# A change to a kernel

A Trainium2 kernel in Tile. Each change is traced through the code before it is run; then its result is given, and at the end why.

## The inputs

From the reference program:

~~~python
D_MODEL = 1024
BATCH = 1
SEQ = 256
DEPTH = 1
ML_HEADS = 4
ML_HEAD_DIM = 256
ML_W = ML_HEADS * ML_HEAD_DIM
ML_CHUNK = 64
SC_W = D_MODEL
CONV_K = 3
SB_HEADS = 16
SB_HEAD_DIM = 64
SB_W = SB_HEADS * SB_HEAD_DIM
SB_BLOCK = 128
N_BRANCH = 3
D_FF = 4 * D_MODEL
EPS = 1e-6
SPLIT_SIZES = (ML_W, ML_W, ML_W, ML_W, ML_HEADS, ML_HEADS,
               SC_W, SC_W, SC_W,
               SB_W, SB_W, SB_W,
               D_MODEL, D_MODEL, D_MODEL)
N_IN = sum(SPLIT_SIZES)
LRU_WIDTH = D_MODEL // 4
LRU_BLOCKS = 4
LRU_BLOCK_W = LRU_WIDTH // LRU_BLOCKS
LRU_CONV = 4
LRU_C = 8.0
GLA_HEADS = 4
GLA_DV = (D_MODEL // 4) // GLA_HEADS
GLA_DK = GLA_DV // 2
GLA_GATE_RANK = 16
GLA_TAU = 16.0
GLA_CHUNK = 64
MOBA_HEADS = 8
MOBA_DH = (D_MODEL // 2) // MOBA_HEADS
MOBA_BLOCK = 256
MOBA_TOPK = 3
MOBA_Q_CHUNK = 128
REL_BUCKETS = 32
REL_MAX_DIST = 128
D_FF_2 = -(-8 * D_MODEL // (3 * 256)) * 256
GLA_QK_W = GLA_HEADS * GLA_DK
GLA_V_W = GLA_HEADS * GLA_DV
RMS_EPS = 1e-6
def setup_inputs(seed=0):
    out = dict(first_inputs(seed))
    for name, value in second_inputs(seed + 1).items():
        if name != "x":
            out[name + "_2"] = value
    return out
def setup_inputs(seed=0):
    import zlib
    import numpy as np
    out = dict(_drawn_inputs(seed))
    spreads = {}
    factors = {'ml_norm_g': 4.042,
     'post_mix_norm_2': 3.472,
     'pre_ffn_norm_2': 3.398,
     'post_ffn_norm_2': 17.692,
     'lru_conv_b_2': 2.773,
     'lru_ba_2': 64.0,
     'lru_bx_2': 58.444,
     'gla_gate_b_2': 8.0,
     'gla_norm_2': 5.184,
     'rel_bias_2': 2.998}
    for name, (base, spread) in spreads.items():
        noise = np.random.default_rng([zlib.crc32(name.encode()), seed]).standard_normal(out[name].shape)
        drawn = base * np.exp(spread * noise) if base else spread * noise
        out[name] = __import__('jax').numpy.asarray(drawn.astype(out[name].dtype))
    for name, factor in factors.items():
        out[name] = (out[name] * factor).astype(out[name].dtype)
    return out
~~~

## The kernel

This version passes the check below. Parts that the changes do not touch are left out, as marked.

~~~python
import math
from contextlib import ExitStack
import numpy as np
import concourse.bass as bass
import concourse.tile as tile
from concourse import mybir
from concourse._compat import with_exitstack
F32 = mybir.dt.float32
F32R = mybir.dt.float32r
BF16 = mybir.dt.bfloat16
AF = mybir.ActivationFunctionType
ALU = mybir.AluOpType
AX = mybir.AxisListType
P = 128
S = 256
D = 1024
KD = 8
EPS = 1e-6
NEG = -1.0e30
ML_H, SB_H, MB_H, GL_H = 4, 16, 8, 4
RAW_BUFS, HI_BUFS, LO_BUFS, ACT_BUFS, T4_BUFS, T6_BUFS = 3, 4, 4, 10, 8, 3
LO_CUT, HI_CUT = 2, 2
_COLS = (("norm_mix", "norm_mix_g"), ("conv_w", "conv_w"), ("lru_conv_w", "lru_conv_w_2"),
# ... lines 24 to 29 stand in the diff
def _constants():
    c = np.zeros((P, C_W), np.float32)
    i = np.arange(P)
    c[:, C_ID:C_ID + P] = np.eye(P)
    c[:, C_MS:C_MS + P] = np.where(i[None, :] < i[:, None], 0.0, NEG)
    c[:, C_MS + P] = -NEG
    c[:, C_MC:C_MC + P] = np.where(i[:, None] <= i[None, :], 0.0, NEG)
    c[:, C_GM:C_GM + P] = (i[:, None] <= i[None, :]) & (i[:, None] // 64 == i[None, :] // 64)
    c[:, C_BD:C_BD + 256] = i[:, None] // 32 == np.arange(256)[None, :] // 64
    for h in range(4):
        c[h, C_SEL + h * P:C_SEL + (h + 1) * P] = -1.0
    for j in range(384):
        n = 256 - j
        if n < 0:
            c[:8, C_NG + j] = NEG
            continue
        if n < 16:
            b = n
        else:
# ... lines 49 to 54 stand in the diff
    V, SC, PE, GP = nc.vector, nc.scalar, nc.tensor, nc.gpsimd
    const = ctx.enter_context(tc.tile_pool(name="const", bufs=1))
    wraw = ctx.enter_context(tc.tile_pool(name="wraw", bufs=RAW_BUFS))
    wlo = ctx.enter_context(tc.tile_pool(name="wlo", bufs=LO_BUFS))
    whi = ctx.enter_context(tc.tile_pool(name="whi", bufs=HI_BUFS))
    act = ctx.enter_context(tc.tile_pool(name="act", bufs=1))
    tmp = ctx.enter_context(tc.tile_pool(name="tmp", bufs=1))
# ... lines 62 to 68 left out
    def big(dt=F32, name="a"):
        return raw_big(dt, name)[:, 0:KD * S].rearrange("p (k s) -> p k s", k=KD)
# ... lines 71 to 74 left out
    def t4(dt=F32, name="t", n=512):
        nact[0] += 1
        return tmp.tile([P, 520], dt, tag="t4", bufs=T4_BUFS, name=f"{name}{nact[0]}")[:, 0:n]
    def t6(dt=F32, name="t"):
        nact[0] += 1
        return tmp.tile([P, 2, 386], dt, tag="t6", bufs=T6_BUFS, name=f"{name}{nact[0]}")
    def small(shape, name, dt=F32):
        return sm.tile(shape, dt, tag="s_" + name, name=name)
    def mmbank():
        return psum.tile([P, 512], F32, tag="mm", bufs=4, name="mmb")
    def auxbank():
        return psum.tile([P, 2, 512], F32, tag="aux", bufs=2, name="auxb")
    def pair(ap):
        return ap.rearrange("p (j s) -> p j s", j=2)
    def dump(name, ap):
        if dbg is not None and name in dbg:
            nc.sync.dma_start(dbg[name], ap)
    def dump2(name, hi, lo):
        if dbg is not None and name in dbg:
            dd = big(F32, "dd")
            V.tensor_add(dd, hi.bitcast(F32), lo.bitcast(F32))
            nc.sync.dma_start(dbg[name], dd)
    def bcast(dst, src, n):
        nc.sync.dma_start(dst, bass.AP(tensor=src.tensor, offset=src.offset, ap=[[0, P], [1, n]]))
        return dst
    xin = A["x"][0]
    cols = const.tile([P, NCOL], F32, name="cols")
    nc.sync.dma_start(cols, A["cols"])
    xT = big(F32, "xT")
    xg = big(F32R, "xgh"), big(F32R, "xgl")
    x0v = tokview(big(F32, "x0"))
    neghalf = const.tile([P, 4], F32, name="neghalf")
    GP.memset(neghalf, -0.5)
    ident = const.tile([P, P], F32, name="ident")
    ones = const.tile([P, P], F32, name="ones")
# ... lines 110 to 130 stand in the diff
        PE.matmul(o, a_hi, b_lo, start=False, stop=False, **kw)
        return PE.matmul(o, a_lo, b_hi, start=False, stop=last, **kw)
    def split(hi, lo, src):
        return SC.copy(hi, src), V.tensor_sub(lo, src, hi.bitcast(F32))
    def tm(o, x, w, k, kw, t, nn, first, last):
        c = slice(t * P, (t + 1) * P)
        return mm3(o, x[0][:, k, c], x[1][:, k, c], w[0][:, kw, 0:nn], w[1][:, kw, 0:nn], first, last)
    def tmajor(x, W, n0, nn, evac):
        ps = [mmbank() for _ in range(2)]
        for k0 in (0, 4):
            w = load_w(W, k0, 4, n0, nn)
            for k in range(4):
                for t in range(2):
                    tm(ps[t][:, 0:nn], x, w, k0 + k, k, t, nn, k0 + k == 0, k0 + k == KD - 1)
        for t in range(2):
            evac(t, ps[t][:, 0:nn])
    def tmajor4(x, W, evac, eager=4):
        ps = [[mmbank() for _ in range(2)] for _ in range(2)]
        w = [load_w(W, 0, 4, n * 512, 512) for n in range(2)]
        for n in range(2):
            for k in range(4):
                for t in range(2):
                    tm(ps[t][n], x, w[n], k, k, t, 512, k == 0, False)
        w = [load_w(W, 4, 4, n * 512, 512) for n in range(2)]
        for k in range(4, eager):
            for n in range(2):
                for t in range(2):
                    tm(ps[t][n], x, w[n], k, k - 4, t, 512, False, False)
        for t in range(2):
            with ExitStack() as es:
                if t:
                    es.enter_context(tc.issue_after(done.ins))
                for n in range(2):
                    for k in range(eager, KD):
                        done = tm(ps[t][n], x, w[n], k, k - 4, t, 512, False, k == KD - 1)
            for n in range(2):
                evac(t, n, ps[t][n])
# ... lines 168 to 170 left out
    def fpair(x, W, n0, ps, small_=False, w0=None):
        if not small_:
            w = load_w(W, 0, KD, n0, 2 * P)
        for j in range(2):
            if small_:
                w = w0 if w0 and j == 0 else load_w(W, 0, KD, n0 + j * P, P)
                fgroup(ps[:, j * S:(j + 1) * S], x, w, 0, P)
            else:
                fgroup(ps[:, j * S:(j + 1) * S], x, w, j * P, P)
        return pair(ps)
    def fmajor(x, W, n0, nft, evac, small_=0):
# ... lines 182 to 185 left out
        SC.activation(junk, src, AF.Square, scale=n ** -0.5, accum_out=ss)
        return ss
    def rsqrt_eps(ms):
        rs = small([P, 1], "rs")
        V.tensor_scalar(rs, ms, EPS, None, op0=ALU.add)
        GP.tensor_tensor(rs, rs, neghalf[:, 0:1], op=ALU.pow)
        return rs
    def transpose_into(hl, y, gain, t):
        hi, lo = hl
        c = slice(t * P, (t + 1) * P)
        ps = auxbank().rearrange("p b (j s) -> p b j s", j=4)
        for a in range(2):
            for j in range(4):
                PE.transpose(ps[:, a, j, :], y[:, t, (4 * a + j) * P:(4 * a + j + 1) * P], ident)
            k = slice(4 * a, 4 * a + 4)
            if gain is None:
                r = split(hi[:, k, c], lo[:, k, c], ps[:, a])
            else:
                yt = t4(F32, "yt").rearrange("p (j s) -> p j s", j=4)
                V.tensor_mul(yt, ps[:, a], gain[:, k, None].to_broadcast([P, 4, P]))
                r = split(hi[:, k, c], lo[:, k, c], yt)
        return r
    def transposed(y, gain, name):
        hl = big(F32R, name + "h"), big(F32R, name + "l")
        for t in range(2):
            transpose_into(hl, y, gain, t)
        return hl
    def row_bcast(dst, rs, ones):
        ps = auxbank()
        for t in range(2):
            dg = t4(F32, "dg", P)
# ... lines 217 to 243 stand in the diff
    GP.memset(sbk[0][64:128], 0.0)
    GP.memset(sbk[1][0:64], 0.0)
    sbvv = tokview(sbv)
    def halves(dst, k, ps):
# ... lines 248 to 257 stand in the diff
    nc.sync.dma_start(maskc, A["const"][:, C_MC:C_MC + P])
    identb = const.tile([P, P], BF16, name="identb")
    V.tensor_copy(identb, ident)
    mask_s = const.tile([P, P + 1], BF16, name="mask_s")
    V.tensor_copy(mask_s, cst[:, 0:P + 1])
    mask_c = const.tile([P, P], BF16, name="mask_c")
    V.tensor_copy(mask_c, maskc)
    seg = const.tile([P, 2, 386], F32, name="seg")
    GP.memset(seg, 0.0)
    V.memset(seg[:, :, 128:129], 1.0)
    V.memset(seg[:, :, 385:386], 1.0)
    fmajor(h, w_in, 8200, 8, lambda a, ps: halves(sbk, a, ps))
    for n in range(2):
        tmajor(h, w_in, 9224 + n * 512, 512,
               lambda t, ps, n=n: SC.copy(sbvv[:, t, n * 512:(n + 1) * 512], ps))
    ysb = big(F32R, "ysbh"), big(F32R, "ysbl")
    skw = dict(skip_group_check=True)
    def p_transposed(p, c, copy):
        tp = auxbank()
# ... lines 277 to 288 left out
    def sb_pair(kt):
        z = auxbank()
        for i in range(2):
            kz = sbk[i][:, kt, :]
            PE.matmul(z[:, i, 0:P], sbq[:, kt, 0:P], kz[:, 0:P], start=True, stop=False, **skw)
            PE.matmul(z[:, i, P + 1:P + 1 + S], sbq[:, kt, P:S], kz, start=False, stop=False, **skw)
            PE.matmul(z[:, i, 0:P + 1], identb, mask_s, start=False, stop=False, **skw)
            PE.matmul(z[:, i, S + 1:S + P + 2], identb, mask_s, start=False, stop=True, **skw)
        g, sg = t6(F32, "g"), t6(F32, "sg")
        SC.activation(g, z[:, :, 0:386], AF.Sigmoid, scale=-1.0)
        SC.activation(sg, z[:, :, 0:386], AF.Sigmoid)
        gf = g.rearrange("p i c -> p (i c)")[:, ::-1]
        V.tensor_tensor_scan(gf, gf, seg.rearrange("p i c -> p (i c)")[:, ::-1], 0.0, op0=ALU.mult, op1=ALU.add)
        V.tensor_mul(sg[:, :, 0:385], sg[:, :, 0:385], g[:, :, 1:386])
        tp, pt = p_transposed(sg, (0, P + 1, S + 1), V.tensor_copy)
        pv(tp, pt, lambda s: sbvv[:, s, :], kt, (ysb[0][:, kt, :], ysb[1][:, kt, :]))
    for kt in range(8):
        sb_pair(kt)
    dump2("ysb", *ysb)
    mlq, mlk = big(F32, "mlq"), big(F32, "mlk")
    fmajor(h, w_in, 0, 8, lambda a, ps: SC.copy(mlq[:, a:a + 2, :], ps))
    fmajor(h, w_in, 1024, 8, lambda a, ps: SC.mul(mlk[:, a:a + 2, :], ps, 0.0625))
    mlv = raw_big(F32, "mlv")[:, 0:2056].rearrange("p (t h c) -> p t h c", t=2, h=ML_H)
    V.memset(mlv[:, :, :, 256:257], 1.0)
    for n in range(2):
# ... lines 314 to 320 stand in the diff
    V.tensor_copy(gwz[:, :, 32:36], gw[:, :, 4:8])
    gwh = t4(F32R, "gwh", KD * 36).rearrange("p (k n) -> p k n", k=KD)
    V.tensor_copy(gwh, gwz)
    gwl = t4(F32R, "gwl", KD * 36).rearrange("p (k n) -> p k n", k=KD)
    V.tensor_sub(gwl, gwz, gwh.bitcast(F32))
    bif = const.tile([64, 1], F32, name="bif")
    nc.sync.dma_start(bif[0:4, :], A["b_if"][0, 0:4].rearrange("(a b) -> a b", b=1))
    nc.sync.dma_start(bif[32:36, :], A["b_if"][0, 4:8].rearrange("(a b) -> a b", b=1))
    gps = mmbank()
    for k in range(KD):
        mm3(gps[:36, :S], gwh[:, k, :], gwl[:, k, :], h[0][:, k, :], h[1][:, k, :], k == 0, k == KD - 1)
# ... lines 332 to 335 left out
    sel = t4(F32, "sel")[0:4, :]
    nc.sync.dma_start(sel, A["const"][0:4, C_SEL:C_SEL + 512])
    cc = t4(F32, "cc")
# ... lines 339 to 341 left out
    SC.activation(gi[0:4, :], gps[0:4, :S], AF.Identity, bias=bif[0:4, :])
    SC.activation(gi[32:36, :], gps[32:36, :S], AF.Identity, bias=bif[32:36, :])
    V.scalar_tensor_tensor(gl[32:36, :], gi[32:36, :], -1.0, gi[32:36, :], op0=ALU.mult, op1=ALU.min)
    SC.activation(gl[32:36, :], gl[32:36, :], AF.Exp)
    SC.activation(gl[32:36, :], gl[32:36, :], AF.Ln, bias=1.0)
    V.scalar_tensor_tensor(gl[0:4, :], gi[32:36, :], 0.0, gl[32:36, :], op0=ALU.min, op1=ALU.subtract)
    V.tensor_tensor_scan(gB, cc[0:4, 0:S], gl[0:4, :], 0.0, op0=ALU.mult, op1=ALU.add)
    V.tensor_sub(G[0:4, :], gi[0:4, :], gB)
    V.tensor_tensor_scan(gM[:, 0:S], cc[0:4, S:2 * S], G[0:4, :], 0.0, op0=ALU.add, op1=ALU.max)
    V.tensor_copy(gM[:, S:S + P], gM[:, P:S])
    V.tensor_add(gm, gB, gM[:, 0:S])
    SC.activation(G[32:36, :], gm, AF.Exp, scale=-1.0)
    gtp = auxbank()
    for t in range(2):
        PE.transpose(gtp[:, 0, t * 36:(t + 1) * 36], G[0:36, t * P:(t + 1) * P], ident[0:36, 0:36])
    gT = const.tile([P, 2, 36], F32, name="gT")
    V.tensor_copy(gT, gtp[:, 0, 0:72].rearrange("p (t a) -> p t a", t=2))
    hmlv = tokview(big(F32, "hml"))
    def ml_head(hd):
        ws = auxbank()
        wp, sp = ws[:, 0, :], ws[:, 1, :]
# ... lines 363 to 369 stand in the diff
            PE.matmul(sp[:, 0:S], mlk[:, 2 * hd + kt, 0:P], mlq[:, 2 * hd + kt, :],
                      start=kt == 0, stop=kt == 1, **skw)
        for kt in range(2):
            PE.matmul(sp[:, S:S + P], mlk[:, 2 * hd + kt, P:S], mlq[:, 2 * hd + kt, P:S],
                      start=kt == 0, stop=kt == 1, **skw)
        V.tensor_mul(w[:, 0:S + P], sp[:, 0:S + P], w[:, 0:S + P])
        hp = auxbank()
        for t in range(2):
            PE.matmul(hp[:, t, 0:257], w[:, t * P:(t + 1) * P], mlv[:, 0, hd, :], start=True, stop=t == 0)
            if t:
                PE.matmul(hp[:, t, 0:257], w[:, S:S + P], mlv[:, 1, hd, :], start=False, stop=True)
        den = small([P, 2, 1], "den")
        V.scalar_tensor_tensor(den, hp[:, :, 256:257], -1.0, gT[:, :, 32 + hd:33 + hd], op0=ALU.mult, op1=ALU.max)
# ... lines 383 to 385 left out
        for t in range(2):
            V.tensor_scalar(hmlv[:, t, hd * 256:(hd + 1) * 256], hp[:, t, 0:256], rd[:, t, :], None, op0=ALU.mult)
    for hd in range(ML_H):
        ml_head(hd)
    dump("hml", hmlv)
    ysc = big(F32R, "ysch"), big(F32R, "yscl")
    for a in range(0, KD, 2):
# ... lines 393 to 397 left out
        cy = pair(t4(F32, "cy"))
        for j in range(2):
            y, z, kt = cy[:, j, :], cz[:, j, :], a + j
            V.tensor_scalar(y, z[:, 2:2 + S], col("conv_w", 16 + kt), None, op0=ALU.mult)
            V.scalar_tensor_tensor(y, z[:, 1:1 + S], col("conv_w", 8 + kt), y, op0=ALU.mult, op1=ALU.add)
            V.scalar_tensor_tensor(y, z[:, 0:S], col("conv_w", kt), y, op0=ALU.mult, op1=ALU.add)
        V.tensor_mul(cy, fpair(h, w_in, 4104 + a * P, mmbank()), cy)
        split(ysc[0][:, a:a + 2, :], ysc[1][:, a:a + 2, :], cy)
    dump2("ysc", *ysc)
    merged = big(F32, "merged")
    mg2 = big(F32R, "mgh"), big(F32R, "mgl")
    def gated(y, gcol, wp, step):
        for a in range(0, KD, 2):
            sg = pair(t4(F32, "sg"))
            SC.activation(sg, fpair(h, w_in, gcol + a * P, mmbank()), AF.Sigmoid)
            ps = fpair(y, wp, a * P, mmbank())
            m = merged[:, a:a + 2, :]
            if step == 0:
                V.tensor_mul(m, ps, sg)
            else:
                V.tensor_mul(sg, ps, sg)
# ... lines 419 to 426 stand in the diff
        SC.activation(so, ps, AF.Sigmoid)
        hv = hmlv[:, t, n * 512:(n + 1) * 512]
        V.tensor_mul(hv, hv, so)
        for j in range(2):
            c = slice(n * 512 + j * 256, n * 512 + (j + 1) * 256)
            rs = rsqrt_eps(mean_sq(hmlv[:, t, c], 256, so[:, j * 256:(j + 1) * 256]))
            V.scalar_tensor_tensor(hmlv[:, t, c], hmlv[:, t, c], rs, mlg[:, c], op0=ALU.mult, op1=ALU.mult)
    for n in range(2):
# ... lines 435 to 441 stand in the diff
    def c2t(n):
        c2n[0] += n
        return c2[:, c2n[0] - n:c2n[0]]
    wab = c2t(512).rearrange("p (i k m) -> p i k m", i=2, k=2)
    GP.memset(wab, 0.0)
    for i, nm_ in enumerate(("lru_wa_2", "lru_wx_2")):
# ... lines 448 to 456 stand in the diff
    V.tensor_sub(lwl, lw, lwh.bitcast(F32))
    gw2 = c2t(P)[0:16, :]
    nc.sync.dma_start(gw2, A["gla_gate_w2_2"][0])
    gmask = c2t(P)
    nc.sync.dma_start(gmask, A["const"][:, C_GM:C_GM + P])
    bd = c2t(S)
    nc.sync.dma_start(bd, A["const"][:, C_BD:C_BD + S])
# ... lines 464 to 466 left out
    glag = bcast(c2t(S), A["gla_norm_2"], S)
    relb = t4(F32, "relb", 8)[0:32, :]
    nc.sync.dma_start(relb, A["rel_bias_2"])
    oh = t4(F32, "oh", 384)[0:32, :]
    nc.sync.dma_start(oh, A["const"][0:32, C_OH:C_OH + 384])
    ng = t4(F32, "ng", 384)[0:8, :]
    nc.sync.dma_start(ng, A["const"][0:8, C_NG:C_NG + 384])
    rps = auxbank()
    PE.matmul(rps[0:8, 0, 0:384], relb, oh, start=True, stop=True)
    rrow = t4(F32, "rrow", 384)[0:8, :]
# ... lines 477 to 490 left out
    lamc = col("lru_lambda", 0, 2)
    V.scalar_tensor_tensor(ea[:, 0, :], lamc, -1.0, lamc, op0=ALU.mult, op1=ALU.min)
    SC.activation(ea[:, 0, :], ea[:, 0, :], AF.Exp)
    V.tensor_scalar(ea[:, 1, :], ea[:, 0, :], 2.0, None, op0=ALU.add)
# ... lines 495 to 498 left out
    for n in (17, 15, 13, 11, 9, 7, 5, 3):
        V.scalar_tensor_tensor(ea[:, 5, :], ea[:, 5, :], 1.0 / n, ea[:, 4, :], op0=ALU.add, op1=ALU.mult)
    V.scalar_tensor_tensor(ea[:, 5, :], ea[:, 5, :], 1.0, ea[:, 3, :], op0=ALU.add, op1=ALU.mult)
    V.tensor_scalar(ea[:, 6, :], lamc, -1.0, 0.0, op0=ALU.mult, op1=ALU.max)
    V.scalar_tensor_tensor(ea[:, 6, :], ea[:, 5, :], 2.0, ea[:, 6, :], op0=ALU.mult, op1=ALU.add)
    V.tensor_scalar(ea[:, 7, :], ea[:, 6, :], -8.0, None, op0=ALU.mult)
    x1v = tokview(big(F32, "x1"))
    x0bv = tokview(big(F32, "x0b"))
    for t in range(2):
        nc.sync.dma_start(x0bv[:, t, :], xin[t * P:(t + 1) * P, :])
    def x1_out(t, n, ps):
        c = slice(n * 512, (n + 1) * 512)
        V.tensor_add(x1v[:, t, c], ps, x0bv[:, t, c])
# ... lines 512 to 518 stand in the diff
        junk = t4(F32, "junk")
        sa = [mean_sq(x1v[:, t, n * 512:(n + 1) * 512], D, junk) for n in range(2)]
        V.scalar_tensor_tensor(rq[t], sa[0], EPS, sa[1], op0=ALU.add, op1=ALU.add)
        V.reciprocal(rq[t], rq[t])
    def ffn(mid, widths, Wd, evac):
        nc_ = len(widths)
        nk = sum(widths)
        dps = []
        def down(c, f):
            if not dps:
                dps.extend([[mmbank() for _ in range(2)] for _ in range(2)])
            k0, w = sum(widths[:c]), widths[c]
            wd = [load_w(Wd, k0, w, n * 512, 512) for n in range(2)]
            last = c == nc_ - 1
            if last:
                order = [(t, n, k) for t in range(2) for n in range(2) for k in range(w)]
            else:
                order = [(t, n, k) for n in range(2) for k in range(w) for t in range(2)]
            for t, n, k in order:
                cs = slice(t * P, (t + 1) * P)
                mm3(dps[t][n], f[:, k, cs], f[:, 4 + k, cs], wd[n][0][:, k, :], wd[n][1][:, k, :],
                    k0 + k == 0, k0 + k == nk - 1)
                if last and k == w - 1:
                    evac(t, n, dps[t][n])
        prev = None
        for c in range(nc_):
            f = big(F32R, "f")
            mid(c, widths[c], f)
            if prev is not None:
                down(c - 1, prev)
            prev = f
        down(nc_ - 1, prev)
    def put_T(f, r, ps, t, w):
        for j in range(w):
            PE.transpose(ps[:, j * P:(j + 1) * P], r[:, j * P:(j + 1) * P], ident)
        c = slice(t * P, (t + 1) * P)
        split(f[:, 0:w, c], f[:, 4:4 + w, c], ps[:, 0:w * P].rearrange("p (j s) -> p j s", j=w))
    def mid1(c, w, f):
        if c == 0:
# ... lines 558 to 570 stand in the diff
                tm(ps, h2, w[k // 4], k, k % 4, t, 512, k == 0, k == KD - 1)
            r = t4(F32, "r")
            SC.activation(r, ps, AF.Relu)
            V.tensor_mul(r, ps, r)
            put_T(f, r, mmbank(), t, 4)
    x2v = tokview(big(F32, "x2"))
    def x2_out(t, n, ps):
        c = slice(n * 512, (n + 1) * 512)
        V.scalar_tensor_tensor(x2v[:, t, c], ps, rq[t], x1v[:, t, c], op0=ALU.mult, op1=ALU.add)
# ... lines 580 to 586 stand in the diff
    r12 = [const.tile([P, 1], F32, name=f"r12{t}") for t in range(2)]
    for t in range(2):
        rs = rsqrt_eps(mean_sq(x2v[:, t, :], D, x3v[:, t, :]))
        for n in range(2):
            c = slice(n * 512, (n + 1) * 512)
            V.scalar_tensor_tensor(x3v[:, t, c], x2v[:, t, c], rs, nfg[n], op0=ALU.mult, op1=ALU.mult)
        nc.sync.dma_start(x3d[:, t, :], x3v[:, t, :])
        rs2 = rsqrt_eps(mean_sq(x3v[:, t, :], D, x2v[:, t, :]))
        V.tensor_mul(r12[t], rs, rs2)
    dump("x3", x3v)
    rB = const.tile([P, S], F32, name="rB")
    row_bcast(rB, r12, ones)
    rBp = rB[:, None, :].to_broadcast([P, 2, S])
    mix = big(F32R, "mixh"), big(F32R, "mixl")
# ... lines 601 to 603 left out
    GP.memset(mk[0][64:128], 0.0)
    GP.memset(mk[1][0:64], 0.0)
# ... lines 606 to 608 left out
        ps = mmbank()
# ... lines 610 to 624 left out
    ps = auxbank()
# ... lines 626 to 638 left out
    V.tensor_scalar(gg, gg, 0.044715, 1.0, op0=ALU.mult, op1=ALU.add)
    V.tensor_mul(gg, gg, lg)
    firsts.append(SC.activation(gg, gg, AF.Tanh, scale=math.sqrt(2.0 / math.pi)))
    V.scalar_tensor_tensor(gg, gg, 1.0, lg, op0=ALU.add, op1=ALU.mult)
    V.tensor_mul(xc, xc, gates[:, 1, :, :])
    gq, gk, gkd, la = (ga[:, i, :] for i in range(4))
    gqd, gkl, cumf = gq, gk, la
    gv, sgo = ga[:, 4:6, :], ga[:, 6:8, :]
    st, gkz = gx[:, 0:4, :], gx[:, 4:8, :]
# ... lines 648 to 651 left out
        ps = mmbank()
# ... lines 653 to 660 left out
        for ins in firsts:
# ... lines 662 to 666 left out
    def mb_proj(a):
        V.scalar_tensor_tensor(mq[:, a:a + 2, :], fpair(g2, w2, 1296 + a * P, mmbank()), 0.125, rBp,
                               op0=ALU.mult, op1=ALU.mult)
        ps = fpair(g2, w2, 1808 + a * P, mmbank())
        V.tensor_mul(mk[0][0:64, a:a + 2, :], ps[0:64], rBp[0:64])
        V.tensor_mul(mk[1][64:128, a:a + 2, :], ps[64:128], rBp[64:128])
# ... lines 673 to 677 left out
    aps = mmbank()
# ... lines 679 to 684 left out
    V.scalar_tensor_tensor(la, la, 0.0, lt, op0=ALU.min, op1=ALU.subtract)
    V.tensor_scalar(la, la, 1.0 / 16.0, None, op0=ALU.mult)
    V.tensor_tensor_scan(cumf, rst.rearrange("p a b -> p (a b)"), la, 0.0, op0=ALU.mult, op1=ALU.add)
    e1 = t4(F32, "e1")
    act6(e1[:, 0:S], cumf, AF.Exp)
    act6(e1[:, S:2 * S], cumf, AF.Exp, scale=-1.0)
    e2 = t4(F32, "e2")
    V.tensor_sub(e2[:, 0:S].rearrange("p (a b) -> p a b", a=4), cum[:, :, 63:64].to_broadcast([P, 4, 64]), cum)
    act6(e2[:, 0:S], e2[:, 0:S], AF.Exp)
    dec = const.tile([P, 4], F32, name="dec")
    act6(dec, cum[:, :, 63:64].rearrange("p a b -> p (a b)"), AF.Exp)
    gklT = e2[:, S:2 * S].rearrange("p (t a) -> p t a", t=2)
    act6(aa, lga, AF.Exp)
    V.tensor_mul(lga, aa, aa)
    V.scalar_tensor_tensor(mu, lga, 1.0, mu, op0=ALU.add, op1=ALU.mult)
    act6(mu, mu, AF.Ln)
    act6(mu, mu, AF.Exp, scale=0.5)
    V.memset(mu[:, :, 0:1], 1.0)
    V.tensor_mul(xc, xc, mu)
    for k in range(2):
        V.tensor_tensor_scan(xc[:, k, :], aa[:, k, :], xc[:, k, :], 0.0, op0=ALU.mult, op1=ALU.add)
    V.scalar_tensor_tensor(xc, gg, 0.5, xc, op0=ALU.mult, op1=ALU.mult)
    split(mix[0][:, 0:2, :], mix[1][:, 0:2, :], xc)
# ... lines 708 to 740 stand in the diff
        for hd in range(4):
            PE.matmul(op[:, hd * 64:(hd + 1) * 64], am[:, hd, :], gv[:, t, hd * 64:(hd + 1) * 64],
                      start=False, stop=hd == 3, **skw)
        o_ = og[:, t, :]
        V.tensor_copy(o_, op[:, 0:S])
        sq = t4(F32, "sq", S)
        V.tensor_mul(sq, o_, o_)
        s4 = small([P, 4], "s4")
        V.tensor_reduce(s4, sq.rearrange("p (h d) -> p h d", h=4), axis=AX.X, op=ALU.add)
        V.tensor_scalar(s4, s4, 1.0 / 64.0, EPS, op0=ALU.mult, op1=ALU.add)
        r4 = small([P, 4], "r4")
        GP.tensor_tensor(r4, s4, neghalf, op=ALU.pow)
# ... lines 753 to 763 stand in the diff
        lp = auxbank()
        for i in range(2):
            PE.matmul(lp[:, i, 0:P], mq[:, kt, 0:P], mk[i][:, kt, 0:P], start=True, stop=True, **skw)
            PE.matmul(lp[:, i, P:384], mq[:, kt, P:S], mk[i][:, kt, :], start=True, stop=True, **skw)
        l = t6(F32, "l")
        V.tensor_add(l[:, :, 0:384], lp[:, :, 0:384], bias[:, :, 0:384])
        nm, se, ri = small([P, 4], "nm"), small([P, 4], "se"), small([P, 4], "ri")
        for j, (c0, n) in enumerate(segs):
            V.tensor_reduce(nm[:, 2 * j:2 * j + 2], l[:, :, c0:c0 + n], axis=AX.X, op=ALU.max, negate=True)
        for j, (c0, n) in enumerate(segs):
            for i in range(2):
                q = 2 * j + i
                act6(l[:, i, c0:c0 + n], l[:, i, c0:c0 + n], AF.Exp, bias=nm[:, q:q + 1], accum_out=se[:, q:q + 1])
        V.reciprocal(ri, se)
        for j, (c0, n) in enumerate(segs):
            for i in range(2):
                q = 2 * j + i
                SC.mul(l[:, i, c0:c0 + n], l[:, i, c0:c0 + n], ri[:, q:q + 1])
        return l
# ... lines 783 to 797 stand in the diff
    x3bv = tokview(big(F32, "x3b"))
    for t in range(2):
# ... lines 800 to 822 stand in the diff
        return f
    h4 = big(F32R, "h4h"), big(F32R, "h4l")
    def x4_out(t, c):
# ... lines 826 to 832 stand in the diff
        junk = t4(F32, "junk")
# ... lines 834 to 848 stand in the diff
                for k in range(KD):
                    tm(ps[:, i, :], h4, w, k, k, t, S, k == 0, k == KD - 1)
            r = t4(F32, "r", S)
            SC.activation(r, ps[:, 0, :], AF.Silu, scale=rf[t][0])
            V.tensor_mul(r, ps[:, 1, :], r)
            put_T(f, r, mmbank(), t, 2)
    def mid2(c, w, f):
        if c == 0:
            return first2(f)
# ... lines 858 to 865 stand in the diff
            V.tensor_mul(r, pu, r)
            split(f[:, a:a + 2, :], f[:, 4 + a:6 + a, :], r)
    pfg = bcast(flat(big(F32, "pfg"))[:, 0:D], A["post_ffn_norm_2"], D)
    xov = tokview(big(F32, "xo"))
# ... lines 870 to 883 stand in the diff
    arrays, aps = {}, {}
    host = {name: np.ascontiguousarray(inputs[name]) for name in _INS}
    host["const"] = _constants()
    host["xT"] = np.ascontiguousarray(host["x"][0].T)
# ... lines 888 to 900 stand in the diff
    nc, arrays = _build(inputs)
    r = _run(nc, [arrays], core_ids=[0])
    return r.results[0]["out_0_dram"]
~~~

## The check

Each version is built for the chip and then run in the instruction-level simulator with its race detector on. The run must end, and the outputs must be finite and agree with the reference within bounds. A version can fail by a data race, a semaphore race, a deadlock, NaN or inf, wrong values, a read of memory that it has not written, or a refusal by the build. The simulator fills memory that was never written with NaN and refuses most reads of bytes that still belong to an earlier tile. Tile gives a tile its slot at its first write; tiles of one tag take their slots in the order in which the code first writes them, while other ready work may be reordered; a deadlock over slots is found when the kernel is built.

## Change 1, to the kernel above

~~~diff
--- before.py
+++ after.py
@@ -24,6 +24,7 @@
          ("lru_conv_b", "lru_conv_b_2"), ("lru_ba", "lru_ba_2"), ("lru_bx", "lru_bx_2"),
          ("lru_lambda", "lru_lambda_2"), ("gla_gate_b", "gla_gate_b_2"), ("norm_final", "norm_final_g"),
          ("norm_mlp", "norm_mlp_g"), ("pre_mix", "pre_mix_norm_2"), ("pre_ffn", "pre_ffn_norm_2"))
+ORDER = 'p0 s S0 o0 p2 S1 V0 o1 f S2 V1 S3 V2 V3'.split()
 COL = dict(zip((n for n, _ in _COLS), (0, 8, 32, 40, 42, 44, 46, 48, 49, 57, 65, 73)))
 NCOL = 81
 C_ID, C_MS, C_MC, C_GM, C_BD, C_SEL, C_OH, C_NG, C_W = 0, 128, 258, 386, 514, 770, 1282, 1666, 2050
@@ -49,6 +50,18 @@
             b = min(31, 16 + int(math.log(n / 16.0) / math.log(8.0) * 16.0 + 1e-6))
         c[b, C_OH + j] = 1.0
     return c
+class Tiled:
+    def __init__(self, w, ap):
+        self.w, self.ap, self.tiles, self.size = w, ap, [], 0
+    def take(self, k0, nk, n0, nn):
+        t = self.w[k0 * P:(k0 + nk) * P, n0:n0 + nn].reshape(nk, P, nn)
+        self.tiles.append(t)
+        o = self.size
+        self.size += t.size
+        return self.ap[o:o + t.size].rearrange("(p k n) -> p k n", p=P, k=nk)
+    def layout(self):
+        assert self.size == self.w.size
+        return np.concatenate([t.transpose(1, 0, 2).ravel() for t in self.tiles])
 @with_exitstack
 def kernel_body(ctx: ExitStack, tc: tile.TileContext, A: dict, out: bass.AP, dbg=None):
     nc = tc.nc
@@ -110,21 +123,26 @@
     GP.memset(ones, 1.0)
     def col(name, i, n=1):
         return cols[:, COL[name] + i:COL[name] + i + n]
-    behind = []
-    def load_w(W, k0, nk, n0, nn, ahead=False):
-        raw = wraw.tile([P, 2048], F32, tag="raw", name="raw")[:, 0:nk * nn].rearrange("p (k n) -> p k n", k=nk)
-        nc.sync.dma_start(raw, W[k0 * P:(k0 + nk) * P, n0:n0 + nn].rearrange("(k p) n -> p k n", p=P))
-        hi = whi.tile([P, 2048], F32R, tag="hi", name="hi")[:, 0:nk * nn].rearrange("p (k n) -> p k n", k=nk)
-        lo = wlo.tile([P, 2048], F32R, tag="lo", name="lo")[:, 0:nk * nn].rearrange("p (k n) -> p k n", k=nk)
+    behind, last_lo = [], [None]
+    def load_w(W, k0, nk, n0, nn, ahead=False, parts=1, then=None):
+        raw, hi, lo = (pool.tile([P, 2048], dt, tag=tag, name=tag)[:, 0:nk * nn].rearrange("p (k n) -> p k n", k=nk)
+                       for pool, dt, tag in ((wraw, F32, "raw"), (whi, F32R, "hi"), (wlo, F32R, "lo")))
         with ExitStack() as es:
             for ins in () if ahead else behind:
                 es.enter_context(tc.issue_after(ins.ins))
-            st_ = max(1, nk // HI_CUT)
-            for k in range(0, nk, st_):
-                SC.copy(hi[:, k:k + st_], raw[:, k:k + st_])
-            st_ = max(1, nk // LO_CUT)
-            for k in range(0, nk, st_):
-                V.tensor_sub(lo[:, k:k + st_], raw[:, k:k + st_], hi[:, k:k + st_].bitcast(F32))
+            np_ = nk // parts
+            for i in range(parts):
+                nc.sync.dma_start(raw[:, i * np_:(i + 1) * np_], W.take(k0 + i * np_, np_, n0, nn))
+                for cut, lo_part in ((HI_CUT, False), (LO_CUT, True)):
+                    step = max(1, min(np_, nk // cut))
+                    for k in range(i * np_, (i + 1) * np_, step):
+                        c = slice(k, k + step)
+                        if lo_part:
+                            last_lo[0] = V.tensor_sub(lo[:, c], raw[:, c], hi[:, c].bitcast(F32))
+                        else:
+                            SC.copy(hi[:, c], raw[:, c])
+                if then is not None:
+                    then(i)
         return hi, lo
     def mm3(o, a_hi, a_lo, b_hi, b_lo, first, last, **kw):
         PE.matmul(o, a_hi, b_hi, start=first, stop=False, **kw)
@@ -217,27 +235,28 @@
             V.tensor_scalar(dg, ident, rs[t], None, op0=ALU.mult)
             PE.matmul(ps[:, 0, t * P:(t + 1) * P], ones, dg, start=True, stop=True)
         V.tensor_copy(dst, ps[:, 0, 0:S])
-    w_in = A["w_in"][0]
-    w_first = load_w(w_in, 0, KD, 7176, P)
-    for k in range(0, KD, 2):
-        nc.sync.dma_start(xT[:, k:k + 2, :], A["xT"][k * P:(k + 2) * P, :].rearrange("(k p) s -> p k s", p=P))
-        for j in (k, k + 1):
-            g = col("norm_mix", j)
-            SC.mul(xg[0][:, j, :], xT[:, j, :], g)
-            V.scalar_tensor_tensor(xg[1][:, j, :], xT[:, j, :], g, xg[0][:, j, :].bitcast(F32),
-                                   op0=ALU.mult, op1=ALU.subtract)
-    nc.sync.dma_start(ident, A["const"][:, C_ID:C_ID + P])
-    for t in range(2):
-        nc.sync.dma_start(x0v[:, t, :], xin[t * P:(t + 1) * P, :])
+    w_in = A["w_in"]
+    def load_x(i):
+        for k in range(4 * i, 4 * i + 4, 2):
+            nc.sync.dma_start(xT[:, k:k + 2, :], A["xT"][k * P:(k + 2) * P, :].rearrange("(k p) s -> p k s", p=P))
+            for j in (k, k + 1):
+                g = col("norm_mix", j)
+                SC.mul(xg[0][:, j, :], xT[:, j, :], g)
+                V.scalar_tensor_tensor(xg[1][:, j, :], xT[:, j, :], g, xg[0][:, j, :].bitcast(F32),
+                                       op0=ALU.mult, op1=ALU.subtract)
+    w_first = load_w(w_in, 0, KD, 7176, P, parts=2, then=load_x)
     rB0 = const.tile([P, S], F32, name="rB0")
     rB0p = rB0[:, None, :].to_broadcast([P, 2, S])
     h = big(F32R, "hh"), big(F32R, "hl")
     def norm0():
         junk = tokview(big(F32, "hj"))
         row_bcast(rB0, [rsqrt_eps(mean_sq(x0v[:, t, :], D, junk[:, t, :])) for t in range(2)], ones)
-        for k in range(KD):
-            V.scalar_tensor_tensor(xT[:, k, :], xT[:, k, :], col("norm_mix", k), rB0, op0=ALU.mult, op1=ALU.mult)
-        for k in range(0, KD, 4):
+    def norm0_h(k0, after):
+        for k in range(k0, k0 + 4):
+            with tc.issue_after(after.ins):
+                GP.tensor_scalar(xT[:, k, :], xT[:, k, :], col("norm_mix", k), None, op0=ALU.mult)
+                GP.tensor_tensor(xT[:, k, :], xT[:, k, :], rB0, op=ALU.mult)
+        for k in range(k0, k0 + 4, 4):
             split(h[0][:, k:k + 4, :], h[1][:, k:k + 4, :], xT[:, k:k + 4, :])
     sbq, sbv = big(F32, "sbq"), big(F32, "sbv")
     sbk = big(F32, "sbke"), big(F32, "sbko")
@@ -248,10 +267,15 @@
         SC.copy(dst[0][0:64, k:k + 2, :], ps[0:64])
         SC.copy(dst[1][64:128, k:k + 2, :], ps[64:128])
     sbq_ps = [fpair(xg, w_in, 7176 + a * P, mmbank(), True, w_first if a == 0 else None) for a in (0, 2)]
+    nc.sync.dma_start(ident, A["const"][:, C_ID:C_ID + P])
+    for t in range(2):
+        nc.sync.dma_start(x0v[:, t, :], xin[t * P:(t + 1) * P, :])
     norm0()
     for a in range(0, 8, 2):
         ps = sbq_ps[a // 2] if a < 4 else fpair(xg, w_in, 7176 + a * P, mmbank())
         V.scalar_tensor_tensor(sbq[:, a:a + 2, :], ps, 0.125, rB0p, op0=ALU.mult, op1=ALU.mult)
+        if a >= 4:
+            norm0_h(2 * a - 8, last_lo[0])
     cst = t4(F32, "cst", 257)
     nc.sync.dma_start(cst, A["const"][:, C_MS:C_MS + 257])
     maskc = t4(F32, "maskc", P)
@@ -314,7 +338,7 @@
         tmajor(h, w_in, 2048 + n * 512, 512,
                lambda t, ps, n=n: SC.copy(mlv[:, t, 2 * n:2 * n + 2, 0:256], pair(ps)))
     gw = t4(F32, "gw", KD * 8).rearrange("p (k n) -> p k n", k=KD)
-    nc.sync.dma_start(gw, w_in[:, 4096:4104].rearrange("(k p) n -> p k n", p=P))
+    nc.sync.dma_start(gw, w_in.take(0, KD, 4096, 8))
     gwz = t4(F32, "gwz", KD * 36).rearrange("p (k n) -> p k n", k=KD)
     GP.memset(gwz, 0.0)
     V.tensor_copy(gwz[:, :, 0:4], gw[:, :, 0:4])
@@ -363,7 +387,7 @@
         PE.matmul(wp[:, 0:S + P], sel[:, hd * P:(hd + 1) * P], gM, start=True, stop=False, **skw)
         PE.matmul(wp[:, 0:P], identb, mask_c, start=False, stop=False, **skw)
         PE.matmul(wp[:, S:S + P], identb, mask_c, start=False, stop=True, **skw)
-        w = t4(F32, "w")
+        w = t6(F32, "w").rearrange("p i c -> p (i c)")
         SC.activation(w[:, 0:S], wp[:, 0:S], AF.Exp, bias=gT[:, 0, hd:hd + 1])
         SC.activation(w[:, S:S + P], wp[:, S:S + P], AF.Exp, bias=gT[:, 1, hd:hd + 1])
         for kt in range(2):
@@ -419,8 +443,8 @@
                 V.tensor_add(m, m, sg)
             if step == 2:
                 split(mg2[0][:, a:a + 2, :], mg2[1][:, a:a + 2, :], m)
-    gated(ysc, 11272, A["w_sc_proj"][0], 0)
-    gated(ysb, 12296, A["w_sb_proj"][0], 1)
+    gated(ysc, 11272, A["w_sc_proj"], 0)
+    gated(ysb, 12296, A["w_sb_proj"], 1)
     mlg = bcast(flat(big(F32, "mlg"))[:, 0:D], A["ml_norm_g"], D)
     def ml_o(t, ps, n):
         so = t4(F32, "so")
@@ -435,7 +459,7 @@
         tmajor(h, w_in, 3072 + n * 512, 512, lambda t, ps, n=n: ml_o(t, ps, n))
     dump("yml", hmlv)
     yml = transposed(hmlv, None, "yml")
-    gated(yml, 10248, A["w_ml_proj"][0], 2)
+    gated(yml, 10248, A["w_ml_proj"], 2)
     dump("merged", merged)
     c2 = raw_big(F32, "c2")
     c2n = [0]
@@ -448,9 +472,9 @@
         for b in range(4):
             r0 = (b % 2) * 64
             nc.sync.dma_start(wab[r0:r0 + 64, i, b // 2, r0:r0 + 64], A[nm_][0, b])
-    w2 = A["w_in_2"][0]
+    w2 = A["w_in_2"]
     lw = c2t(128).rearrange("p (k n) -> p k n", k=KD)
-    nc.sync.dma_start(lw, w2[:, 1024:1040].rearrange("(k p) n -> p k n", p=P))
+    nc.sync.dma_start(lw, w2.take(0, KD, 1024, 16))
     lwh = const.tile([P, KD, 16], F32R, name="lwh")
     V.tensor_copy(lwh, lw)
     lwl = const.tile([P, KD, 16], F32R, name="lwl")
@@ -512,7 +536,7 @@
         if n == 1:
             behind[:] = transpose_into(h2, x1v, col("norm_mlp", 0, 8), t)
     h2 = big(F32R, "h2h"), big(F32R, "h2l")
-    tmajor4(mg2, A["w_out"][0], x1_out)
+    tmajor4(mg2, A["w_out"], x1_out)
     dump("x1", x1v)
     rq = [const.tile([P, 1], F32, name=f"rq{t}") for t in range(2)]
     for t in range(2):
@@ -558,13 +582,13 @@
             return first1(f)
         ps = auxbank()
         for a in range(0, w, 2):
-            u = fpair(h2, A["w_up"][0], (c * 4 + a) * P, ps[:, a // 2, :])
+            u = fpair(h2, A["w_up"], (c * 4 + a) * P, ps[:, a // 2, :])
             r = pair(t4(F32, "r"))
             SC.activation(r, u, AF.Relu)
             V.tensor_mul(r, u, r)
             split(f[:, a:a + 2, :], f[:, 4 + a:6 + a, :], r)
     def first1(f):
-        w = [load_w(A["w_up"][0], k0, 4, 0, 512, True) for k0 in (0, 4)]
+        w = [load_w(A["w_up"], k0, 4, 0, 512, True) for k0 in (0, 4)]
         for t in range(2):
             ps = mmbank()
             for k in range(KD):
@@ -580,7 +604,7 @@
         if n == 1:
             behind[:] = transpose_into(g2, x2v, gcol2, t)
     g2 = big(F32R, "g2h"), big(F32R, "g2l")
-    ffn(mid1, [4] * 8, A["w_down"][0], x2_out)
+    ffn(mid1, [4] * 8, A["w_down"], x2_out)
     nfg = [bcast(t4(F32, "nfg"), A["norm_final_g"][n * 512:(n + 1) * 512], 512) for n in range(2)]
     x3v = tokview(big(F32, "x3"))
     x3d = dram.tile([P, 2, D], F32, name="x3d")
@@ -708,33 +732,32 @@
     ps = fpair(g2, w2, 512, mmbank())
     V.scalar_tensor_tensor(gq, ps[:, 0, :], 32.0 ** -0.5, rB, op0=ALU.mult, op1=ALU.mult)
     V.tensor_mul(gk, ps[:, 1, :], rB)
-    mb_proj(0)
     V.tensor_mul(gqd, gq, e1[:, 0:S])
     V.tensor_mul(gkd, gk, e1[:, S:2 * S])
     V.tensor_mul(gkl, gk, e2[:, 0:S])
     for hd in range(4):
         V.tensor_scalar(gkz[:, hd, :], gkd, bd[:, hd * 64:hd * 64 + 1], None, op0=ALU.mult)
-    kps = mmbank()
-    for t in range(2):
-        PE.transpose(kps[:, t * P:(t + 1) * P], gkl[:, t * P:(t + 1) * P], ident)
-    V.tensor_copy(gklT, kps[:, 0:S].rearrange("p (t a) -> p t a", t=2))
-    V.memset(st[:, 0, :], 0.0)
-    for n in range(3):
-        sp_ = mmbank()
-        r0 = (n % 2) * 64
-        PE.matmul(sp_[:, :S], gklT[r0:r0 + 64, n // 2, :], gv[r0:r0 + 64, n // 2, :], start=True, stop=True)
-        kvm = t4(F32, "kvm", S)
-        V.tensor_mul(kvm, sp_[:, :S], bd)
-        V.scalar_tensor_tensor(st[:, n + 1, :], st[:, n, :], dec[:, n:n + 1], kvm, op0=ALU.mult, op1=ALU.add)
+    def gla_state():
+        kps = mmbank()
+        for t in range(2):
+            PE.transpose(kps[:, t * P:(t + 1) * P], gkl[:, t * P:(t + 1) * P], ident)
+        V.tensor_copy(gklT, kps[:, 0:S].rearrange("p (t a) -> p t a", t=2))
+        V.memset(st[:, 0, :], 0.0)
+        for n in range(3):
+            sp_ = mmbank()
+            r0 = (n % 2) * 64
+            PE.matmul(sp_[:, :S], gklT[r0:r0 + 64, n // 2, :], gv[r0:r0 + 64, n // 2, :], start=True, stop=True)
+            kvm = t4(F32, "kvm", S)
+            V.tensor_mul(kvm, sp_[:, :S], bd)
+            V.scalar_tensor_tensor(st[:, n + 1, :], st[:, n, :], dec[:, n:n + 1], kvm, op0=ALU.mult, op1=ALU.add)
     og = t4(F32, "og").rearrange("p (t a) -> p t a", t=2)
-    for t in range(2):
-        ao = auxbank()
+    def gla_out(t):
+        ao, op = mmbank(), mmbank()
         tc_ = slice(t * P, (t + 1) * P)
         for hd in range(4):
-            PE.matmul(ao[:, 0, hd * P:(hd + 1) * P], gkz[:, hd, tc_], gqd[:, tc_], start=True, stop=True, **skw)
+            PE.matmul(ao[:, hd * P:(hd + 1) * P], gkz[:, hd, tc_], gqd[:, tc_], start=True, stop=True, **skw)
         am = t4(F32, "am").rearrange("p (h c) -> p h c", h=4)
-        V.tensor_mul(am, ao[:, 0, :].rearrange("p (h c) -> p h c", h=4), gmask[:, None, :].to_broadcast([P, 4, P]))
-        op = ao[:, 1, :]
+        V.tensor_mul(am, ao.rearrange("p (h c) -> p h c", h=4), gmask[:, None, :].to_broadcast([P, 4, P]))
         for c in range(2):
             PE.matmul(op[c * 64:(c + 1) * 64, 0:S], gqd[:, t * P + c * 64:t * P + (c + 1) * 64], st[:, 2 * t + c, :],
                       start=True, stop=False, **skw)
@@ -753,11 +776,12 @@
         o4 = o_.rearrange("p (h d) -> p h d", h=4)
         V.tensor_mul(o4, o4, r4[:, :, None].to_broadcast([P, 4, 64]))
         V.tensor_mul(o_, o_, sgo[:, t, :])
-    tp = mmbank()
-    for j in range(2):
-        for t in range(2):
-            PE.transpose(tp[:, j * S + t * P:j * S + (t + 1) * P], og[:, t, j * P:(j + 1) * P], ident)
-    split(mix[0][:, 2:4, :], mix[1][:, 2:4, :], pair(tp))
+    def gla_finish():
+        tp = mmbank()
+        for j in range(2):
+            for t in range(2):
+                PE.transpose(tp[:, j * S + t * P:j * S + (t + 1) * P], og[:, t, j * P:(j + 1) * P], ident)
+        split(mix[0][:, 2:4, :], mix[1][:, 2:4, :], pair(tp))
     segs = ((0, P), (P, S))
     def mb_scores(kt):
         bias = load_bias(kt)
@@ -783,15 +807,13 @@
     def mb_values(kt, l):
         tp, pt = p_transposed(l, (0, P, S), SC.copy)
         pv(tp, pt, lambda s: mvv[:, s, :], kt, (mix[0][:, 4 + kt, :], mix[1][:, 4 + kt, :]))
-    ls = []
-    for a in (0, 2):
-        if a:
-            mb_proj(a)
-        for kt in (a, a + 1):
-            ls.append(mb_scores(kt))
-            if kt:
-                mb_values(kt - 1, ls[kt - 1])
-    mb_values(3, ls[3])
+    ls = {}
+    def score(kt):
+        ls[kt] = mb_scores(kt)
+    def value(kt):
+        mb_values(kt, ls[kt])
+    for step in ORDER:
+        {"p": mb_proj, "s": gla_state, "o": gla_out, "f": gla_finish, "S": score, "V": value}[step[0]](*map(int, step[1:]))
     dump2("mix", *mix)
     pmg = bcast(flat(big(F32, "pmg"))[:, 0:D], A["post_mix_norm_2"], D)
     x4v = tokview(big(F32, "x4"))
@@ -800,23 +822,18 @@
         nc.sync.dma_start(x3bv[:, t, :], x3d[:, t, :])
     mov = tokview(big(F32, "mo"))
     sums = {}
-    def post(gain, dst, res, extra, finish):
+    halves_ = [slice(0, 512), slice(512, 1024)]
+    def post(gain, dst, res, extra, finish, cuts):
         def f(t, n, ps):
             c = slice(n * 512, (n + 1) * 512)
             sums[t, n] = mean_sq(ps, D, dst[:, t, c])
             V.tensor_mul(mov_[0][:, t, c], ps, gain[:, c])
             if n == 1:
                 rs = small([P, 1], "prs")
-                if extra is None:
-                    V.scalar_tensor_tensor(rs, sums[t, 0], EPS, sums[t, 1], op0=ALU.add, op1=ALU.add)
-                else:
-                    V.tensor_add(rs, sums[t, 0], sums[t, 1])
-                    V.tensor_scalar(rs, rs, extra[t][1], EPS, op0=ALU.mult, op1=ALU.add)
+                GP.tensor_scalar(rs, sums[t, 0], sums[t, 1], EPS if extra is None else extra[t][1],
+                                 op0=ALU.add, op1=ALU.add)
                 GP.tensor_tensor(rs, rs, neghalf[:, 0:1], op=ALU.pow)
-                if extra is not None:
-                    V.tensor_mul(rs, rs, extra[t][0])
-                for m in range(2):
-                    c = slice(m * 512, (m + 1) * 512)
+                for c in cuts[t]:
                     V.scalar_tensor_tensor(dst[:, t, c], mov_[0][:, t, c], rs, res[:, t, c],
                                            op0=ALU.mult, op1=ALU.add)
                     finish(t, c)
@@ -826,7 +843,7 @@
         if c.start:
             behind[:] = transpose_into(h4, x4v, col("pre_ffn", 0, 8), t)
     mov_ = [mov]
-    tmajor4(mix, A["w_out_2"][0], post(pmg, x4v, x3bv, None, x4_out), 6)
+    tmajor4(mix, A["w_out_2"], post(pmg, x4v, x3bv, None, x4_out, [halves_] * 2), 6)
     dump("x4", x4v)
     rf = []
     for t in range(2):
@@ -834,15 +851,15 @@
         sa = [mean_sq(x4v[:, t, n * 512:(n + 1) * 512], D, junk) for n in range(2)]
         r1, r2 = const.tile([P, 1], F32, name=f"rf{t}"), const.tile([P, 1], F32, name=f"rf2{t}")
         V.scalar_tensor_tensor(r1, sa[0], EPS, sa[1], op0=ALU.add, op1=ALU.add)
+        V.tensor_scalar(r2, r1, EPS, None, op0=ALU.mult)
         GP.tensor_tensor(r1, r1, neghalf[:, 0:1], op=ALU.pow)
-        V.tensor_mul(r2, r1, r1)
         rf.append((r1, r2))
     rB4 = const.tile([P, S], F32, name="rB4")
     row_bcast(rB4, [rf[0][0], rf[1][0]], ones)
     rB4p = rB4[:, None, :].to_broadcast([P, 2, S])
-    widths2 = [2, 4, 4, 4, 4, 2, 2]
+    widths2 = [2, 4, 4, 4, 4, 4]
     def first2(f):
-        wg, wu = (load_w(A[nm][0], 0, KD, 0, S, True) for nm in ("w_ffn_gate_2", "w_ffn_up_2"))
+        wg, wu = (load_w(A[nm], 0, KD, 0, S, True) for nm in ("w_ffn_gate_2", "w_ffn_up_2"))
         for t in range(2):
             ps = pair(mmbank())
             for i, w in enumerate((wg, wu)):
@@ -858,8 +875,8 @@
         for a in range(0, w, 2):
             ps = auxbank()
             n0 = (sum(widths2[:c]) + a) * P
-            pg = fpair(h4, A["w_ffn_gate_2"][0], n0, ps[:, 0, :])
-            pu = fpair(h4, A["w_ffn_up_2"][0], n0, ps[:, 1, :])
+            pg = fpair(h4, A["w_ffn_gate_2"], n0, ps[:, 0, :])
+            pu = fpair(h4, A["w_ffn_up_2"], n0, ps[:, 1, :])
             r = pair(t4(F32, "r"))
             V.tensor_mul(r, pg, rB4p)
             SC.activation(r, r, AF.Silu)
@@ -870,14 +887,16 @@
     fov = tokview(big(F32, "fo"))
     def store(t, c):
         nc.sync.dma_start(out[0, t * P:(t + 1) * P, c], xov[:, t, c])
-    fin = post(pfg, xov, x4v, rf, store)
+    fin = post(pfg, xov, x4v, rf, store, [halves_, halves_[:1] + [slice(512, 768), slice(768, 1024)]])
     mov_[0] = fov
-    ffn(mid2, widths2, A["w_ffn_down_2"][0], fin)
+    ffn(mid2, widths2, A["w_ffn_down_2"], fin)
 _INS = ["x", "norm_mix_g", "w_in", "b_if", "ml_norm_g", "conv_w", "w_ml_proj", "w_sc_proj", "w_sb_proj", "w_out",
         "norm_mlp_g", "w_up", "w_down", "norm_final_g", "pre_mix_norm_2", "post_mix_norm_2", "pre_ffn_norm_2",
         "post_ffn_norm_2", "w_in_2", "w_out_2", "lru_conv_w_2", "lru_conv_b_2", "lru_wa_2", "lru_ba_2", "lru_wx_2",
         "lru_bx_2", "lru_lambda_2", "gla_gate_w2_2", "gla_gate_b_2", "gla_norm_2", "rel_bias_2", "w_ffn_gate_2",
         "w_ffn_up_2", "w_ffn_down_2"]
+_TILED = ["w_in", "w_ml_proj", "w_sc_proj", "w_sb_proj", "w_out", "w_up", "w_down", "w_in_2", "w_out_2",
+          "w_ffn_gate_2", "w_ffn_up_2", "w_ffn_down_2"]
 def _build(inputs, dbg_shapes=None):
     import concourse.bacc as _bacc
     nc = _bacc.Bacc("TRN2", target_bir_lowering=False, num_devices=1)
@@ -888,13 +907,18 @@
     host["cols"] = np.ascontiguousarray(np.concatenate([host[src].reshape(-1, P) for _, src in _COLS]).T)
     for name, a in host.items():
         arrays[f"in_{name}_dram"] = a
-        aps[name] = nc.dram_tensor(f"in_{name}_dram", a.shape, mybir.dt.from_np(a.dtype), kind="ExternalInput").ap()
+        shape = (a.size,) if name in _TILED else a.shape
+        aps[name] = nc.dram_tensor(f"in_{name}_dram", shape, mybir.dt.from_np(a.dtype), kind="ExternalInput").ap()
+        if name in _TILED:
+            aps[name] = Tiled(a[0], aps[name])
     out = nc.dram_tensor("out_0_dram", (1, S, D), F32, kind="ExternalOutput").ap()
     dbg = None
     if dbg_shapes:
         dbg = {n: nc.dram_tensor(f"dbg_{n}", s, F32, kind="ExternalOutput").ap() for n, s in dbg_shapes.items()}
     with tile.TileContext(nc, schedule_with_timeline_sim=True) as tc:
         kernel_body(tc, aps, out, dbg)
+    for name in _TILED:
+        arrays[f"in_{name}_dram"] = aps[name].layout()
     return nc, arrays
 def kernel(**inputs):
     from concourse.bass_utils import run_bass_kernel_spmd as _run
~~~

### Trace

1. Hunks in order.
- `ORDER`, class `Tiled`: step strings, and host repacking of weights to flat `(p k n)` blocks.
- `load_w`: all three `tile()` calls come first; parts, `then`, `last_lo`.
- `load_x`, `norm0_h`: xT is scaled in two GpSimd operations; the ident and x0 DMAs move later.
- `gw` and `lw` come through `take`. `ml_head` takes `w` from tag t6.
- `[0]` is dropped from tiled weights.
- GLA becomes `gla_state`, `gla_out`, `gla_finish`; `ao` and `op` use tag mm instead of aux.
- `post`: new epsilon algebra on GpSimd, and `cuts`. `r2` is redefined. `widths2` has six entries.
- `_build` declares flat tensors and fills them after tracing.

2. Does `Tiled` deliver the bytes that the old strided DMA did? For w_first, part 0 takes `w[0:512, 7176:7304].reshape(4, P, 128)`, laid out by `t.transpose(1, 0, 2).ravel()`. Position (p,k,n) holds row k*128+p, which is the old `"(k p) n -> p k n"`. Part 1 starts at row 512 and lands in `raw[:, 4:8]`, with flat offset 65536. A later part=1 load of [4,512] covers 2048 floats per partition. `gw` takes [128,8,8] and `lw` takes [128,8,16]; both match their destinations.

3. Is each weight element taken exactly once, so that `assert self.size == self.w.size` holds? Query columns 7176..8200: w_first 128, j=1 128, a=2 two of 128, a=4 and a=6 256 each; total 1024. Then 8200 (1024), 9224 (2x512), 0, 1024, 2048, 4096 (8), 3072, and gates at 10248, 11272, 12296. The 4104 range is visible; the other two convolution ranges are in lines left out. w_up: 512 from `first1` plus 7x2x256 gives 4096. w_down: 8x4 k-tiles times two halves. Several w_in_2 loads stand in left-out lines. Nothing printed repeats a range.

4. widths2: D_FF_2 = 11*256 = 2816, or 22 tiles; 2+5*4 = 22. `first2` takes columns 0:256. Chunk 1 starts at 256 and chunk 5 at 18*128 = 2304, ending at 2816. In `down(5)`, k0 = 18, and k = 3 gives 21 = nk-1, so stop and evacuation both fire. Each load is 4*512 = 2048 columns. `dps` holds four mm banks and `mid2` uses only aux banks after that; `first2` uses mm before `dps` exists. The slots suffice.

5. Can `load_w` disturb slots? First writes are raw (DMA), hi, lo, one per tag, so the order per tag is unchanged. With nk=8 and parts=2, step = min(4,4) = 4, so all of hi and lo is written. `load_x(0)` writes xT k=0..3 and xg 0..3; `load_x(1)` writes 4..7. All eight exist before the first `fpair(xg, ...)`. `cols` is loaded earlier. `behind` is empty there. The DMA now sits inside the contexts, but such a context orders only instructions on the named instruction's engine.

6. Is x0 or ident read too early? Both DMAs stand before `norm0()`, whose `mean_sq(x0v...)` and `row_bcast` are the first readers. rB0 is written in `norm0` before the query evacuations.

7. `norm0_h(2 * a - 8, ...)`: a=4 gives k 0..3, a=6 gives k 4..7. xT is multiplied by gain, then by rB0, in SBUF, on the same partitions. The old product was the same up to rounding. Every xg read of xT precedes it in code, so the write-after-read is tracked. The `issue_after` names a Vector subtraction while the block traces only GpSimd, so it adds no edge and can form no cycle. h is first read at `fmajor(h, w_in, 8200, ...)`, after both calls.

8. Large-tile slots (ACT_BUFS 10). New first-write order: xT, xgh, xgl, sbke, sbko, x0, hj, sbq, hh, hl: exactly ten. The eleventh is sbv, after x0 and hj have had their last uses in `norm0`. Neither waits on sbv, so a slot comes free.

9. `ml_head` w: [128,2,386] flattened is 772 wide; the activations write 0:256 and 256:384, and only 0:384 is read. One t6 slot of three per head; the earlier sb tiles have finished reading.

10. GLA order: p0, s, S0, o0, p2, S1, V0, o1, f, S2, V1, S3, V2, V3. `"s"[1:]` is empty, so `gla_state()` gets no argument; "p2" calls `mb_proj(2)`. S2 and S3 need projection 2 and follow it. `st` is complete after s, before o0. `gkz` and `gqd` precede the loop. `og` halves are written by o0 and o1, before f. `mvv` is produced in lines left out, before this region. The relative order of S and V steps equals the old sequence, so t6 pressure is unchanged.

11. PSUM: mm has four one-bank slots. p0 uses two, kps and three sp_ follow one by one, then ao and op. ao is freed by the `am` multiply, op by `V.tensor_copy(o_, op[:, 0:S])`; neither waits on a later mm tile. Does `op` accumulate correctly? c=0 starts quadrants 0-1 and c=1 quadrants 2-3 of a bank; the Trainium skill's PSUM page says a start clears bits only in the bank and quadrants it writes. The four later matmuls add over all partitions with set bits. ao's four starts clear bits, not data, and nothing accumulates there.

12. t4 (8 slots): `og` is requested before the kvm tiles but first written after them and after `am`. Long holders are e2 until `gla_state` ends and og until f. Others are short, so no full ring waits on itself in the printed lines.

13. `post` algebra. With v = ms+EPS and r1 = v^-0.5, the old factor was r1/sqrt(m*r1^2+EPS) = 1/sqrt(m+EPS*v). The new one is `sums0 + sums1 + r2` with r2 = EPS*v, to the power -0.5. These are equal. r2 is computed before the in-place pow on r1, and that pow is a tracked write after read. Without extra, EPS is added. Operands are [P,1] fp32 in SBUF, never PSUM, which GpSimd cannot touch.

14. `cuts`: t=1 gives 0:512, 512:768, 768:1024, covering the row once. The junk written to `dst` by `mean_sq` is overwritten before each store. `x4_out` still gets halves_, so `c.start` is 512 only once per t.

15. `_build`: `aps[name].layout()` replaces the arrays after tracing and before the run. 1-D DRAM access patterns are already used for `b_if` and `norm_final_g`.

16. Nothing found breaks order, coverage or values. The riskiest new access is the flat `take` read; it closes on `np.concatenate([t.transpose(1, 0, 2).ravel() ...])` and the size assertion. What remains is exact coverage in left-out loads and build acceptance of GpSimd `tensor_scalar` with pointer scalars. The forecast is a pass.

Verdict before the run: it passes the check (chance of passing: 85 in 100).

### Result

The version passed the check.

## Why change 1 passed

A near version was refused by the build:

~~~text
ValueError: I-334: Engine Pool is invalid for TensorScalarPtr instruction. Must be DVE. A scalar_tensor_tensor runs only on the Vector engine (DVE), and the compiler refuses the program. Use nc.vector.scalar_tensor_tensor
  line 924, in kernel: nc, arrays = _build(inputs)
  line 918, in _build: kernel_body(tc, aps, out, dbg)
  line 277, in kernel_body: norm0_h(2 * a - 8, last_lo[0])
  line 257, in norm0_h: GP.scalar_tensor_tensor(xT[:, k, :], xT[:, k, :], col("norm_mix", k), rB0, op0=ALU.mult, op1=ALU.mult)
~~~

From that version to this one:

~~~diff
--- before.py
+++ after.py
@@ -255,5 +255,6 @@
         for k in range(k0, k0 + 4):
             with tc.issue_after(after.ins):
-                GP.scalar_tensor_tensor(xT[:, k, :], xT[:, k, :], col("norm_mix", k), rB0, op0=ALU.mult, op1=ALU.mult)
+                GP.tensor_scalar(xT[:, k, :], xT[:, k, :], col("norm_mix", k), None, op0=ALU.mult)
+                GP.tensor_tensor(xT[:, k, :], xT[:, k, :], rB0, op=ALU.mult)
         for k in range(k0, k0 + 4, 4):
             split(h[0][:, k:k + 4, :], h[1][:, k:k + 4, :], xT[:, k:k + 4, :])
~~~

The easiest place to break was the move of the `xT` scaling to GpSimd in `norm0_h`. The old loop fused gain and `rB0` in one `V.scalar_tensor_tensor`, legal on Vector. The near version wrote the same fused form as `GP.scalar_tensor_tensor(...)`, and the build refused it: "Engine Pool is invalid for TensorScalarPtr instruction. Must be DVE. A scalar_tensor_tensor runs only on the Vector engine". The traceback names that line, reached from `norm0_h(2 * a - 8, last_lo[0])`.

The passing version splits it into `GP.tensor_scalar(..., col("norm_mix", k), None, op0=ALU.mult)` and `GP.tensor_tensor(..., rB0, op=ALU.mult)`. The product is the same, (x * gain) * rB0, and all operands lie in SBUF, so the rule that GpSimd cannot touch PSUM is kept.

The deciding rule comes from the message. Its words name `TensorScalarPtr`, yet a GpSimd `tensor_scalar` with a per-partition scalar built here, so the ban is shown only for `scalar_tensor_tensor`. `post` relies on the same form in `GP.tensor_scalar(rs, sums[t, 0], sums[t, 1], ...)`. The remaining `scalar_tensor_tensor` calls in these hunks stay on `V`. How the chip itself orders the two GpSimd instructions is not run.

The trace in hindsight. Step 7 checked the two GpSimd multiplications for value, tracking and the ordering edge, but not for engine legality. Step 16 left that as an open doubt, "build acceptance of GpSimd `tensor_scalar` with pointer scalars", and ranked the flat `take` read above it. The result settles that doubt and also the exact coverage that step 3 could not complete. Steps 3, 8, 10, 12 and 13 rested partly on left-out lines, among them the remaining weight loads, `raw_big`, the writer of `mvv`, `load_bias` and part of `mean_sq`.

To carry over. When a fused Vector operation is moved to GpSimd, check that the builder accepts that very operation there: here `scalar_tensor_tensor` is refused, while separate `tensor_scalar` and `tensor_tensor` on SBUF operands build.
